# A change to a kernel

A Trainium2 kernel in Tile. Each change is traced through the code before it is run; then its result is given, and at the end why.

## The inputs

From the reference program:

~~~python
D_MODEL = 1024
BATCH = 1
SEQ = 256
DEPTH = 2
GRID_W = 64
CTX_LEN = 256
MLSTM_HEADS = 4
MLSTM_HEAD_DIM = D_MODEL // MLSTM_HEADS
D_MLSTM = MLSTM_HEADS * MLSTM_HEAD_DIM
MLSTM_CHUNK = 64
QK_CONV = 5
N_GATES = 2 * 2 * MLSTM_HEADS
FOURIER_GROUPS = 4
D_FOURIER = D_MODEL
FOURIER_GROUP_DIM = D_FOURIER // FOURIER_GROUPS
D_CONV = D_MODEL
DW_KERNEL = 31
D_FF = 2816
N_BRANCH = 3
D_BRANCH = D_MODEL
ALPHA = (2 * DEPTH) ** 0.25
BETA = (8 * DEPTH) ** -0.25
LN_EPS = 1e-5
IN_SIZES = (D_MLSTM, D_MLSTM, D_MLSTM, N_GATES, D_MLSTM, D_FOURIER, D_CONV, D_CONV, N_BRANCH * D_MODEL)
N_IN = sum(IN_SIZES)
N_QKVG = 3 * D_MLSTM + N_GATES
kernel_name = "hybrid_mlstm_fnet_conformer_prefix_dit"
_drawn_inputs = setup_inputs
def setup_inputs(seed: int = 0) -> dict:
    key = jax.random.key(seed)
    ks = jax.random.split(key, 24)
    nrm = lambda k, s: jax.random.normal(k, s, dtype=jnp.float32)
    i_bias = 0.1 * nrm(ks[10], (DEPTH, 2, 1, MLSTM_HEADS))
    f_bias = jnp.linspace(3.0, 6.0, MLSTM_HEADS, dtype=jnp.float32) + 0.1 * nrm(ks[11], (DEPTH, 2, 1, MLSTM_HEADS))
    return {
        "x": nrm(ks[0], (BATCH, SEQ, D_MODEL)),
        "c": nrm(ks[1], (BATCH, D_MODEL)),
        "ctx": nrm(ks[2], (BATCH, CTX_LEN, D_MODEL)),
        "c_ctx": nrm(ks[3], (D_MODEL,)),
        "w_ada": nrm(ks[4], (DEPTH, D_MODEL, 9 * D_MODEL)) * (0.5 * D_MODEL ** -0.5),
        "b_ada": 0.02 * nrm(ks[5], (DEPTH, 9 * D_MODEL)),
        "ln_g": 1.0 + 0.02 * nrm(ks[6], (DEPTH, 3, D_MODEL)),
        "ln_b": 0.02 * nrm(ks[7], (DEPTH, 3, D_MODEL)),
        "ffn_w1": nrm(ks[8], (DEPTH, 2, D_MODEL, D_FF)) * D_MODEL ** -0.5,
        "ffn_w3": nrm(ks[9], (DEPTH, 2, D_MODEL, D_FF)) * D_MODEL ** -0.5,
        "ffn_w2": nrm(ks[12], (DEPTH, 2, D_FF, D_MODEL)) * (D_FF ** -0.5 * BETA),
        "w_in": nrm(ks[13], (DEPTH, D_MODEL, N_IN)) * D_MODEL ** -0.5,
        "b_gates": jnp.concatenate([i_bias, f_bias], axis=2).reshape(DEPTH, N_GATES),
        "qk_conv_w": nrm(ks[14], (DEPTH, QK_CONV, 2 * D_MLSTM)) * QK_CONV ** -0.5,
        "mh_norm_g": 1.0 + 0.02 * nrm(ks[15], (DEPTH, D_MLSTM)),
        "dw_w": nrm(ks[16], (DEPTH, DW_KERNEL, D_CONV)) * DW_KERNEL ** -0.5,
        "dw_b": 0.02 * nrm(ks[17], (DEPTH, D_CONV)),
        "conv_norm_g": 1.0 + 0.02 * nrm(ks[18], (DEPTH, D_CONV)),
        "conv_norm_b": 0.02 * nrm(ks[19], (DEPTH, D_CONV)),
        "w_branch": nrm(ks[20], (DEPTH, N_BRANCH, D_BRANCH, D_MODEL)) * D_BRANCH ** -0.5,
        "w_out": nrm(ks[21], (DEPTH, D_MODEL, D_MODEL)) * (D_MODEL ** -0.5 * BETA),
    }
def setup_inputs(seed=0):
    import zlib
    import numpy as np
    out = dict(_drawn_inputs(seed))
    spreads = {}
    factors = {'ctx': 2.706,
     'c_ctx': 3.442,
     'b_ada': 5.534,
     'mh_norm_g': 49.999,
     'dw_b': 8.0,
     'conv_norm_g': 38.649,
     'conv_norm_b': 36.773}
    for name, (base, spread) in spreads.items():
        noise = np.random.default_rng([zlib.crc32(name.encode()), seed]).standard_normal(out[name].shape)
        drawn = base * np.exp(spread * noise) if base else spread * noise
        out[name] = jnp.asarray(drawn.astype(out[name].dtype))
    for name, factor in factors.items():
        out[name] = (out[name] * factor).astype(out[name].dtype)
    return out
~~~

## The kernel

This version passes the check below.

~~~python
import math
from contextlib import ExitStack
import numpy as np
import concourse.bass as bass
from concourse import mybir
F32 = mybir.dt.float32
F32R = mybir.dt.float32r
AF = mybir.ActivationFunctionType
ALU = mybir.AluOpType
PSUM = bass.MemoryType.PSUM
L = 2
P = 128
D = 1024
KT = 8
TX = 256
NH = 4
DH = 256
FF = 2816
FT = 22
GROUPS = [range(0, 6), range(6, 14), range(14, 22)]
QKC = 5
DWC = 31
ALPHA = (2 * L) ** 0.25
EPS = 1e-5
GRID_W = 64
C_ADA = 0
C_LNG = 72
C_LNB = 96
C_QK = 120
C_MH = 200
C_DW = 208
C_DWB = 456
C_CNG = 464
C_CNB = 472
C_BG = 480
NPC = 481
T_Q, T_K, T_O, T_F, T_CV, T_CG, T_MG = 0, 8, 16, 24, 32, 40, 48
NST = 72
XR = slice(0, TX)
CR = slice(TX, 2 * TX)
def hybrid_kernel(tc, x, ctx, pos, cc, wada, pcol, w1, w3, w2a, w2b, wst, wv, wg, wbr, wout, dfc, dft, idn, out):
    nc = tc.nc
    es = ExitStack()
    cst = es.enter_context(tc.tile_pool(name="cst", bufs=1))
    wp = es.enter_context(tc.tile_pool(name="wp", bufs=4))
    sp = es.enter_context(tc.tile_pool(name="sp", bufs=1))
    sm = es.enter_context(tc.tile_pool(name="sm", bufs=1))
    mmp = es.enter_context(tc.tile_pool(name="mmp", bufs=4, space=PSUM))
    atp = es.enter_context(tc.tile_pool(name="atp", bufs=4, space=PSUM))
    drp = es.enter_context(tc.tile_pool(name="drp", bufs=1, space=bass.MemoryType.DRAM))
    cnt = [0]
    def nm(s):
        cnt[0] += 1
        return f"{s}_{cnt[0]}"
    def slot(name, w=512, dt=F32):
        return sp.tile([P, 516], dt, tag="S", bufs=NS, name=nm(name))[:, :w]
    def aslot(name, w=512, dt=F32):
        return sp.tile([P, 516], dt, tag="A", bufs=NA, name=nm(name))[:, :w]
    def own(name, bufs, w=512, full=512):
        return sp.tile([P, full], F32, tag=name, bufs=bufs, name=nm(name))[:, :w]
    def small(name, w, bufs=1):
        return sm.tile([P, w], F32, tag=name, bufs=bufs, name=nm(name))
    def bank(pool, name):
        return pool.tile([P, 512], F32, tag="ps", name=nm(name))
    act = nc.scalar.activation
    V = nc.vector
    PE = nc.tensor
    ident = cst.tile([P, P], F32, name="ident")
    nc.sync.dma_start(out=ident, in_=idn)
    sc = cst.tile([P, KT, 32], F32, name="sc")
    cct = cst.tile([P, KT, 2], F32, name="cct")
    nc.sync.dma_start(out=cct, in_=cc)
    pc = cst.tile([P, L, NPC], F32, name="pc")
    onem = cst.tile([P, P], F32, name="onem")
    nc.gpsimd.memset(onem, 1.0 / D)
    ones = cst.tile([P, TX], F32, name="ones")
    nc.gpsimd.memset(ones, 1.0)
    mhalf = cst.tile([P, 8], F32, name="mhalf")
    nc.gpsimd.memset(mhalf, -0.5)
    nc.gpsimd.memset(sc, 0.0)
    act(sc[:, :, 0:2], cct, AF.Silu)
    RT = cst.tile([P, 512], F32, name="RT")
    RM = cst.tile([P, 512], F32, name="RM")
    RMh = cst.tile([P, 512], F32R, name="RMh")
    RMl = cst.tile([P, 512], F32R, name="RMl")
    identr = cst.tile([P, P], F32R, name="identr")
    V.tensor_copy(identr, ident)
    me = cst.tile([P, 2], F32, name="me")
    nc.gpsimd.memset(RT, 0.0)
    nc.gpsimd.memset(RM, 0.0)
    nc.gpsimd.memset(me, 0.0)
    ada = [cst.tile([P, 9, 2, KT], F32, name=f"ada{l}") for l in range(L)]
    mod = [cst.tile([P, 3, 2, 2, KT], F32, name=f"mod{l}") for l in range(L)]
    lng = cst.tile([P, L, 2, 24], F32, name="lng")
    qkw = cst.tile([P, L, 80], F32, name="qkw")
    dww = cst.tile([P, L, 256], F32, name="dww")
    mhg = cst.tile([P, L, KT], F32, name="mhg")
    def col(l, c):
        return pc[:, l, c:c + 1]
    def prep_params():
        for l in range(L):
            V.tensor_scalar(lng[:, l, 0, :], pc[:, l, C_LNG:C_LNG + 24], ALPHA, None, op0=ALU.mult)
            V.tensor_scalar(lng[:, l, 1, :], pc[:, l, C_LNB:C_LNB + 24], ALPHA, None, op0=ALU.mult)
            V.tensor_copy(qkw[:, l, 0:40], pc[:, l, C_QK:C_QK + 40])
            V.tensor_scalar(qkw[:, l, 40:80], pc[:, l, C_QK + 40:C_QK + 80], DH ** -0.5, None, op0=ALU.mult)
            V.tensor_scalar(dww[:, l, 0:248], pc[:, l, C_DW:C_DW + 248], 0.5, None, op0=ALU.mult)
            V.tensor_scalar(mhg[:, l, :], pc[:, l, C_MH:C_MH + 8], 0.5, None, op0=ALU.mult)
    queue = []
    busy = [False]
    def bg(n):
        if busy[0]:
            return
        busy[0] = True
        while n > 0 and queue:
            try:
                next(queue[0])
                n -= 1
            except StopIteration:
                queue.pop(0)
        busy[0] = False
    def flush():
        while queue:
            bg(1)
    rate = [0.0]
    debt = [0.0]
    def tick():
        debt[0] += rate[0]
        n = int(debt[0])
        debt[0] -= n
        bg(n)
    def wchunk(src, w=1024):
        tick()
        with tc.high_priority(offset=PRE):
            raw = wp.tile([P, 1024], F32, tag="raw", bufs=NR, name=nm("raw"))[:, :w]
            nc.sync.dma_start(out=raw, in_=src)
            hi = wp.tile([P, 1024], F32R, tag="hi", bufs=NW, name=nm("whi"))[:, :w]
            lo = wp.tile([P, 1024], F32R, tag="lo", bufs=NW, name=nm("wlo"))[:, :w]
            act(hi, raw, AF.Copy)
            V.tensor_tensor(lo, raw, hi.bitcast(F32), op=ALU.subtract)
        return hi, lo
    def split_into(h, l, src):
        act(h, src, AF.Copy)
        V.tensor_tensor(l, src, h.bitcast(F32), op=ALU.subtract)
    def mm3(ps, W, X, ks, cs, first=True, last=True):
        n = len(ks)
        for i, kt in enumerate(ks):
            wh = W[0][:, i * P:(i + 1) * P]
            wl = W[1][:, i * P:(i + 1) * P]
            xh, xl = X[kt][0][:, cs], X[kt][1][:, cs]
            PE.matmul(ps, wh, xh, start=first and i == 0, stop=False)
            PE.matmul(ps, wh, xl, start=False, stop=False)
            PE.matmul(ps, wl, xh, start=False, stop=last and i == n - 1)
    def proj(tiles, X, nk, T, halves):
        parts = [XR, CR] if halves and T == 512 else [slice(0, T)]
        for r in parts:
            for ps, W, *x_only in tiles:
                if r == XR or not any(x_only):
                    mm3(ps[:, r], W, X, range(nk), r)
    def streams(T):
        return [(0, XR)] if T == TX else [(0, XR), (1, CR)]
    def ada_job(l, v):
        ps = bank(atp, "adaps")
        for kt in range(KT):
            raw = wp.tile([P, 1024], F32, tag="raw", bufs=NR, name=nm("araw"))
            nc.sync.dma_start(out=raw, in_=wada[l, kt * P:(kt + 1) * P, v * D:(v + 1) * D])
            for j in range(4):
                PE.matmul(ps[32 * j:32 * j + 32, 0:256], sc[:, kt, :], raw[:, 256 * j:256 * j + 256],
                          start=kt == 0, stop=kt == KT - 1)
            yield
        rows = own("adar", 1, 256, 256)
        act(rows, ps[:, 0:256], AF.Copy)
        pt = bank(atp, "adat")
        for hf in range(2):
            PE.transpose(pt[:, hf * P:(hf + 1) * P], rows[:, hf * P:(hf + 1) * P], ident)
        view = pt[:, 0:256].rearrange("p (hf j q) -> p j hf q", hf=2, j=4)
        for s in range(2):
            V.tensor_tensor(ada[l][:, v, s, :].rearrange("p (j hf) -> p j hf", hf=2), view[:, :, :, s],
                            pc[:, l, C_ADA + 8 * v:C_ADA + 8 * v + 8].rearrange("p (j hf) -> p j hf", hf=2),
                            op=ALU.add)
        sub, kind = divmod(v, 3)
        if kind == 2 and sub != 1:
            V.tensor_scalar(ada[l][:, v, :, :], ada[l][:, v, :, :], 0.5, None, op0=ALU.mult)
        if kind == 1:
            for s in range(2):
                sh, scl = ada[l][:, v - 1, s, :], ada[l][:, v, s, :]
                A, B = mod[l][:, sub, 0, s, :], mod[l][:, sub, 1, s, :]
                pl, ps_ = (l, sub - 1) if sub else (l - 1, 2)
                g = pc[:, pl, C_LNG + 8 * ps_:C_LNG + 8 * ps_ + 8]
                b = pc[:, pl, C_LNB + 8 * ps_:C_LNB + 8 * ps_ + 8]
                V.scalar_tensor_tensor(A, scl, 1.0, g, op0=ALU.add, op1=ALU.mult)
                V.scalar_tensor_tensor(B, scl, 1.0, b, op0=ALU.add, op1=ALU.mult)
                V.tensor_tensor(B, B, sh, op=ALU.add)
        yield
    def modcol(l, sub, which, s, dt):
        return mod[l][:, sub, which, s, dt:dt + 1]
    def gatecol(l, sub, s, dt):
        return ada[l][:, 3 * sub + 2, s, dt:dt + 1]
    class Norm:
        def __init__(self):
            self.acc = {}
        def add(self, s, y):
            if s not in self.acc:
                a = self.acc[s] = own("acc", 2)
                act(a[:, 256:512], y, AF.Square)
                V.tensor_copy(a[:, 0:256], y)
                return
            a = self.acc[s]
            q = own("sq", 2, 256, 256)
            act(q, y, AF.Square)
            V.tensor_tensor(a[:, 0:256], a[:, 0:256], y, op=ALU.add)
            V.tensor_tensor(a[:, 256:512], a[:, 256:512], q, op=ALU.add)
        def stats(self, s):
            ps = bank(atp, "lnps")
            PE.matmul(ps, onem, self.acc[s], start=True, stop=True)
            tr = own("lnT", 1)
            V.transpose(tr, ps)
            v = tr.rearrange("p (b j) -> p b j", j=32)
            red = small("lnred", 16, 2)
            V.tensor_tensor(red[:, 0:8], v[:, 0:8, 0], v[:, 0:8, 0], op=ALU.mult)
            V.scalar_tensor_tensor(red[:, 8:16], v[:, 8:16, 0], EPS, red[:, 0:8], op0=ALU.add, op1=ALU.subtract)
            rr = small("lnrr", 16, 2)
            nc.gpsimd.tensor_tensor(rr[:, 0:8], red[:, 8:16], mhalf, op=ALU.pow)
            V.scalar_tensor_tensor(rr[:, 8:16], v[:, 0:8, 0], -1.0, rr[:, 0:8], op0=ALU.mult, op1=ALU.mult)
            bc = own("lnbc", 2)
            V.transpose(bc.rearrange("p (b j) -> p b j", j=32), rr.unsqueeze(2).to_broadcast([P, 16, 32]))
            return bc
    def norm_tile(bc, y):
        V.tensor_tensor(y, y, bc[:, 0:256], op=ALU.mult)
        V.tensor_tensor(y, y, bc[:, 256:512], op=ALU.add)
    def new_operand(T):
        return [(slot("opH", T, F32R), slot("opL", T, F32R)) for _ in range(KT)]
    def modulate(src, U, dt, l, sub, s, r):
        u = own("u", 3, 256, 256)
        act(u, src, AF.Identity, scale=modcol(l, sub, 0, s, dt), bias=modcol(l, sub, 1, s, dt))
        split_into(U[dt][0][:, r], U[dt][1][:, r], u)
    def ln_close(bc, s, r, ys, nxt, U):
        for dt in range(KT):
            y = ys[dt][:, r]
            norm_tile(bc, y)
            modulate(y, U, dt, nxt[0], nxt[1], s, r)
    later = []
    def rescale(ys, l, j, T):
        for dt in range(KT):
            y = ys[dt][:, 0:T]
            act(y, y, AF.Identity, scale=lng[:, l, 0, 8 * j + dt:8 * j + dt + 1],
                bias=lng[:, l, 1, 8 * j + dt:8 * j + dt + 1])
    def run_later():
        while later:
            later.pop(0)()
    def ln_output(N, ys, l, j):
        bc = N.stats(0)
        hs = []
        for dt in range(KT):
            y = ys[dt][:, XR]
            norm_tile(bc, y)
            act(y, y, AF.Identity, scale=col(l, C_LNG + 8 * j + dt), bias=col(l, C_LNB + 8 * j + dt))
            if dt % 4 == 3:
                for tt in range(2):
                    ps = bank(atp, "outps")
                    for i in range(4):
                        PE.transpose(ps[:, i * P:(i + 1) * P], ys[dt - 3 + i][:, tt * P:(tt + 1) * P], ident)
                    o = aslot("outs")
                    act(o, ps, AF.Copy)
                    nc.sync.dma_start(out=out[tt * P:(tt + 1) * P, (dt - 3) * P:(dt + 1) * P], in_=o)
    def residual(ps, ys, dt, l, sub, s, r, psr):
        V.scalar_tensor_tensor(ys[dt][:, r], ps[:, psr], gatecol(l, sub, s, dt), ys[dt][:, r],
                               op0=ALU.mult, op1=ALU.add)
    def closing(srcs, ys, l, sub, T, get_chunk, X, ks, nxt, post):
        N = Norm()
        tail = TAIL if T == 512 else 0
        U = None
        for dt in range(KT - tail):
            ps = bank(mmp, "clo")
            mm3(ps[:, 0:T], get_chunk(dt), X, ks, slice(0, T))
            for s, r in streams(T):
                residual(ps, ys, dt, l, sub, s, r, r)
                N.add(s, ys[dt][:, r])
        bcs = {}
        if tail:
            W = {dt: get_chunk(dt) for dt in range(KT - tail, KT)}
            for s, r in streams(T):
                for dt in range(KT - tail, KT):
                    ps = bank(mmp, "clo")
                    mm3(ps[:, 0:256], W[dt], X, ks, r)
                    residual(ps, ys, dt, l, sub, s, r, slice(0, 256))
                    N.add(s, ys[dt][:, r])
                bcs[s] = N.stats(s)
        if nxt is None:
            ln_output(N, ys, l, sub)
            return None
        U = new_operand(T)
        for s, r in streams(T):
            ln_close(bcs[s] if s in bcs else N.stats(s), s, r, ys, nxt, U)
        later.append(lambda: rescale(ys, l, sub, T))
        return U
    def ffn(l, i, X, ys, T, nxt):
        sub = 2 * i
        G = {}
        def gated(fts, halves=False):
            tiles = []
            for ft in fts:
                for n, w in enumerate((w1, w3)):
                    W = ready[ft][n] if ft in ready else wchunk(w[l, i, ft])
                    tiles.append((bank(mmp, "ffps"), W))
                ready.pop(ft, None)
            proj(tiles, X, KT, T, halves)
            for n, ft in enumerate(fts):
                p1, p3 = tiles[2 * n][0], tiles[2 * n + 1][0]
                sg = aslot("sg", T)
                act(sg, p1[:, 0:T], AF.Silu)
                V.tensor_tensor(sg, p3[:, 0:T], sg, op=ALU.mult)
                G[ft] = (aslot("gh", T, F32R), slot("gl", T, F32R))
                split_into(G[ft][0], G[ft][1], sg)
        gated([0, 1], True)
        run_later()
        for ft in range(2, 7):
            gated([ft])
        for gi, grp in enumerate(GROUPS):
            def chunk(dt):
                if gi == 0:
                    return wchunk(w2a[l, i, dt], 768)
                return wchunk(w2b[l, i, gi - 1, dt])
            if gi == 2:
                U = closing(None, ys, l, sub, T, chunk, G, list(grp), nxt, None)
                break
            for dt in range(KT):
                ps = bank(mmp, "w2ps")
                mm3(ps[:, 0:T], chunk(dt), G, list(grp), slice(0, T))
                for s, r in streams(T):
                    residual(ps, ys, dt, l, sub, s, r, r)
            for ft in grp:
                del G[ft]
            for ft in range(grp[-1] + 2, min(grp[-1] + 10, FT)):
                gated([ft])
        return U
    def conv_taps(dst, src, wcols, n, T):
        dv = dst.rearrange("p (s t) -> p s t", t=TX)
        sv = src.rearrange("p (s t) -> p s t", t=TX)
        for j in range(n):
            o = j - n // 2
            if o == 0:
                continue
            a, b = max(0, -o), TX - max(0, o)
            V.scalar_tensor_tensor(dv[:, :, a:b], sv[:, :, a + o:b + o], wcols[:, j:j + 1], dv[:, :, a:b],
                                   op0=ALU.mult, op1=ALU.add)
            yield
    def mixer(l, X, ys, nxt):
        TQ = 512 if l == 0 else TX
        last = l == L - 1
        hs = drp.tile([KT, P, TQ], F32, name=f"hs{l}")
        cs = drp.tile([KT, P, TQ], F32, name=f"cs{l}")
        pg = bank(mmp, "gps")
        first = [(pg, wchunk(wg[l]))]
        early = {}
        for t in (T_K, T_K + 1, T_Q):
            early[t] = bank(mmp, "qk")
            first.append((early[t], wchunk(wst[l, t]), t == T_Q and last))
        proj(first, X, KT, 512, True)
        run_later()
        for dt in range(KT):
            nc.sync.dma_start(out=hs[dt], in_=ys[dt][:, 0:TQ])
        gs = aslot("gs")
        act(gs, pg, AF.Identity, bias=col(l, C_BG))
        lf = aslot("lf")
        mn = aslot("mn")
        act(lf, gs, AF.Abs)
        act(lf, lf, AF.Exp, scale=-1.0)
        act(lf, lf, AF.Ln, bias=ones[:, 0:1])
        V.tensor_scalar(mn, gs, 0.0, None, op0=ALU.min)
        V.tensor_tensor(lf, mn, lf, op=ALU.subtract)
        RF = aslot("RF")
        for s, r in ((1, CR), (0, XR)):
            for d in range(2):
                q = 64 * d
                def rev(ap):
                    return ap[:, ::-1] if d else ap
                V.tensor_tensor_scan(rev(RF[q:q + 4, r]), ones[q + 32:q + 36, :], rev(lf[q + 32:q + 36, r]), 0.0,
                                     op0=ALU.mult, op1=ALU.add)
                V.tensor_tensor(RT[q:q + 4, r], gs[q:q + 4, r], RF[q:q + 4, r], op=ALU.subtract)
                V.tensor_tensor_scan(rev(RM[q:q + 4, r]), rev(RT[q:q + 4, r]), rev(RT[q:q + 4, r]),
                                     0.0 if s else me[q:q + 4, 0:1], op0=ALU.max, op1=ALU.max)
                V.tensor_tensor(RT[q + 32:q + 36, r], RF[q:q + 4, r], RM[q:q + 4, r], op=ALU.add)
                if s:
                    e = r.start if d else r.stop - 1
                    V.tensor_tensor(me[q:q + 4, 0:1], RF[q:q + 4, e:e + 1], RM[q:q + 4, e:e + 1], op=ALU.add)
                    V.tensor_copy(me[q:q + 4, 1:2], RF[q:q + 4, e:e + 1])
        pt = bank(atp, "gt")
        for tt in range(4):
            PE.transpose(pt[:, tt * P:(tt + 1) * P], RT[:, tt * P:(tt + 1) * P], ident)
        pv = pt.rearrange("p (t d q) -> p t d q", t=4, d=2)
        acol = small("acol", 32).rearrange("p (t d h) -> p t d h", t=4, d=2)
        enm = small("enm", 32).rearrange("p (t d h) -> p t d h", t=4, d=2)
        V.tensor_copy(acol, pv[:, :, :, 0:4])
        act(enm, pv[:, :, :, 32:36], AF.Exp, scale=-1.0)
        split_into(RMh, RMl, RM)
        E = small("E", 8)
        idv = ident.rearrange("p (d q) -> p d q", d=2)[:, :, 0:4]
        V.tensor_scalar(E.rearrange("p (d h) -> p d h", d=2), idv, me[:, 1:2], None, op0=ALU.mult)
        pe = bank(atp, "pe")
        PE.matmul(pe[:, 0:8], ones[:, 0:P], E, start=True, stop=True)
        fend = small("fend", 8)
        V.tensor_copy(fend, pe[:, 0:8])
        actx = small("actx", 16).rearrange("p (t d h) -> p t d h", t=2, d=2)
        for t in range(2):
            V.tensor_tensor(actx[:, t], acol[:, 2 + t], fend.rearrange("p (d h) -> p d h", d=2), op=ALU.add)
        NC = Norm()
        def conv_job(dt):
            pcv = bank(mmp, "cv")
            proj([(pcv, wchunk(wst[l, T_CV + dt]))], X, KT, TQ, False)
            yield
            pcg = bank(mmp, "cg")
            proj([(pcg, wchunk(wst[l, T_CG + dt]))], X, KT, TQ, False)
            yield
            z = own("cz", 1, TQ)
            act(z, pcg[:, 0:TQ], AF.Tanh, scale=0.5)
            V.scalar_tensor_tensor(z, z, 1.0, pcv[:, 0:TQ], op0=ALU.add, op1=ALU.mult)
            y = own("cy", 1, TQ)
            wc = dww[:, l, 31 * dt:31 * dt + 31]
            act(y, z, AF.Identity, scale=wc[:, 15:16], bias=col(l, C_DWB + dt))
            for n, _ in enumerate(conv_taps(y, z, wc, DWC, TQ)):
                if n % 2:
                    yield
            for s, r in streams(TQ):
                NC.add(s, y[:, r])
            nc.sync.dma_start(out=cs[dt], in_=y)
            yield
        for dt in range(KT):
            queue.append(conv_job(dt))
        rate[0] = 136.0 / 60
        Ha = [slot("ha", TQ) for _ in range(KT)]
        Vt = {}
        def qk_tile(t, tile, T):
            if t + tile in early:
                ps = early.pop(t + tile)
            else:
                ps = bank(mmp, "qk")
                proj([(ps, wchunk(wst[l, t + tile]))], X, KT, T, False)
            o = slot("qk", T)
            w = qkw[:, l, 5 * (t + tile):5 * (t + tile) + 5]
            act(o, ps[:, 0:T], AF.Identity, scale=w[:, 2:3])
            for _ in conv_taps(o, ps[:, 0:T], w, QKC, T):
                pass
            return o
        def v_pair(hp):
            Ws = [wchunk(wv[l, hp, c]) for c in range(4)]
            for t0 in (0, 2):
                pss = [bank(mmp, "v") for _ in range(2)]
                for kt in range(KT):
                    wh, wl = (w[:, (kt % 2) * 512:(kt % 2) * 512 + 512] for w in Ws[kt // 2])
                    for ps, tt in zip(pss, (t0, t0 + 1)):
                        xh, xl = (a[:, tt * P:(tt + 1) * P] for a in X[kt])
                        PE.matmul(ps, xh, wh, start=kt == 0, stop=False)
                        PE.matmul(ps, xh, wl, start=False, stop=False)
                        PE.matmul(ps, xl, wh, start=False, stop=kt == KT - 1)
                for ps, tt in zip(pss, (t0, t0 + 1)):
                    v = slot("v", 516)
                    vv = v.rearrange("p (h e) -> p h e", h=2)
                    act(vv[:, :, 0:256], ps.rearrange("p (h e) -> p h e", h=2), AF.Copy)
                    V.tensor_scalar(vv[:, :, 256:258], vv[:, :, 0:2], 1.0, 1.0, op0=ALU.min, op1=ALU.max)
                    Vt[2 * hp, tt] = v[:, 0:257]
                    Vt[2 * hp + 1, tt] = v[:, 258:515]
        def attend(h, s, qT, kT, so):
            c0 = TX * s
            def scores(k0):
                ps = bank(atp, "pS")
                for st in range(2):
                    for kt in range(2):
                        PE.matmul(ps[:, st * 256:(st + 1) * 256], kT[kt][:, k0 + st * P:k0 + (st + 1) * P],
                                  qT[kt][:, c0:c0 + 256], start=kt == 0, stop=kt == 1)
                return ps
            pS = scores(c0)
            pC = scores(TX) if s == 0 else None
            lay = [[(0, 0, 256), (256, 128, 128)], [(0, 0, 128), (128, 0, 256)]]
            Pm, Pc = [], []
            for d in range(2):
                pb = bank(atp, "pb")
                pick = identr[:, 64 * d + h:64 * d + h + 1].to_broadcast([P, P])
                PE.matmul(pb[:, 0:256], pick, RMh[:, c0:c0 + 256], start=True, stop=False)
                PE.matmul(pb[:, 0:256], pick, RMl[:, c0:c0 + 256], start=False, stop=True)
                if s == 0:
                    w = aslot("pc")
                    for st in range(2):
                        act(w[:, st * 256:(st + 1) * 256], pb[:, 0:256], AF.Exp, scale=-1.0,
                            bias=actx[:, st, d, h:h + 1])
                    V.tensor_tensor(w, pC, w, op=ALU.mult)
                    Pc.append(w)
                pm = aslot("pm", 384)
                for st, (c, t, n) in enumerate(lay[d]):
                    act(pm[:, c:c + n], pb[:, t:t + n], AF.Exp, scale=-1.0, bias=acol[:, 2 * s + st, d, h:h + 1])
                    dc = c + (st * P - t)
                    sgn = -1 if d else 1
                    nc.gpsimd.affine_select(pm[:, dc:dc + P], pm[:, dc:dc + P], pattern=[[sgn, P]],
                                            compare_op=ALU.is_ge, fill=0.0, base=0, channel_multiplier=-sgn)
                    V.tensor_tensor(pm[:, c:c + n], pS[:, st * 256 + t:st * 256 + t + n], pm[:, c:c + n], op=ALU.mult)
                Pm.append(pm)
            hh = aslot("hh")
            for tt in range(2):
                ho = hh[:, tt * 256:(tt + 1) * 256]
                rc = small("rc", 2, 4)
                for d in range(2):
                    pn = bank(atp, "pn")
                    terms = []
                    for st, (c, t, n) in enumerate(lay[d]):
                        if t <= tt * P < t + n:
                            cc_ = c + tt * P - t
                            terms.append((Pm[d][:, cc_:cc_ + P], Vt[h, 2 * s + st]))
                    if s == 0:
                        for st in range(2):
                            terms.append((Pc[d][:, st * 256 + tt * P:st * 256 + (tt + 1) * P], Vt[h, 2 + st]))
                    for n, (a, b) in enumerate(terms):
                        PE.matmul(pn[:, 0:257], a, b, start=n == 0, stop=n == len(terms) - 1)
                    act(rc[:, d:d + 1], pn[:, 256:257], AF.Abs)
                    V.tensor_scalar(rc[:, d:d + 1], rc[:, d:d + 1], enm[:, 2 * s + tt, d, h:h + 1], None, op0=ALU.max)
                    V.reciprocal(rc[:, d:d + 1], rc[:, d:d + 1])
                    if d == 0:
                        act(ho, pn[:, 0:256], AF.Copy, scale=rc[:, 0:1])
                    else:
                        V.scalar_tensor_tensor(ho, pn[:, 0:256], rc[:, 1:2], ho, op0=ALU.mult, op1=ALU.add)
                st6 = small("st6", 6, 4)
                mv = small("mv", 2, 4)
                V.bn_stats(st6, ho)
                V.bn_aggr(mv, st6)
                rs = small("rs", 2, 4)
                V.tensor_scalar(rs[:, 0:1], mv[:, 1:2], EPS, None, op0=ALU.add)
                nc.gpsimd.tensor_tensor(rs[:, 1:2], rs[:, 0:1], mhalf[:, 0:1], op=ALU.pow)
                V.tensor_scalar(ho, ho, mv[:, 0:1], rs[:, 1:2], op0=ALU.subtract, op1=ALU.mult)
            pT = bank(atp, "pT")
            for vt in range(2):
                for tt in range(2):
                    PE.transpose(pT[:, vt * 256 + tt * P:vt * 256 + tt * P + P],
                                 hh[:, tt * 256 + vt * P:tt * 256 + vt * P + P], ident)
            for vt in range(2):
                V.tensor_tensor(Ha[2 * h + vt][:, c0:c0 + 256], pT[:, vt * 256:(vt + 1) * 256],
                                so[vt][:, c0:c0 + 256], op=ALU.mult)
        for h in range(NH):
            kT = [qk_tile(T_K, 2 * h + i, 512) for i in range(2)]
            if h % 2 == 0:
                v_pair(h // 2)
            qT = [qk_tile(T_Q, 2 * h + i, TQ) for i in range(2)]
            so = []
            for i in range(2):
                dt = 2 * h + i
                ps = bank(mmp, "o")
                proj([(ps, wchunk(wst[l, T_O + dt]))], X, KT, TQ, False)
                o = slot("so", TQ)
                act(o, ps[:, 0:TQ], AF.Tanh, scale=0.5)
                act(o, o, AF.Identity, scale=mhg[:, l, dt:dt + 1], bias=mhg[:, l, dt:dt + 1])
                so.append(o)
            for s, r in reversed(streams(TQ)):
                attend(h, s, qT, kT, so)
        merged = [None] * KT
        def branch(b, H):
            for dt in range(KT):
                pm_ = bank(mmp, "mg")
                proj([(pm_, wchunk(wst[l, T_MG + 8 * b + dt]))], X, KT, TQ, False)
                th = aslot("th", TQ)
                act(th, pm_[:, 0:TQ], AF.Tanh, scale=0.5)
                pb_ = bank(mmp, "br")
                proj([(pb_, wchunk(wbr[l, b, dt]))], H, KT, TQ, False)
                if b == 0:
                    merged[dt] = slot("mrg", TQ)
                    V.scalar_tensor_tensor(merged[dt], th, 1.0, pb_[:, 0:TQ], op0=ALU.add, op1=ALU.mult)
                else:
                    V.scalar_tensor_tensor(th, th, 1.0, pb_[:, 0:TQ], op0=ALU.add, op1=ALU.mult)
                    V.tensor_tensor(merged[dt], merged[dt], th, op=ALU.add)
        def operand_of(src):
            U = []
            for dt in range(KT):
                U.append((slot("opH", TQ, F32R), slot("opL", TQ, F32R)))
                split_into(U[dt][0], U[dt][1], src[dt])
            return U
        branch(0, operand_of(Ha))
        del Ha
        def table(src, w):
            raw = aslot("tabr", w)
            nc.sync.dma_start(out=raw, in_=src)
            t = (aslot("tabh", w, F32R), aslot("tabl", w, F32R))
            split_into(t[0], t[1], raw)
            return t
        chan = table(dfc, 512)
        time = [table(dft[:, k, :], 516) for k in range(2)]
        cosr = aslot("cosr")
        nc.sync.dma_start(out=cosr.rearrange("p (k t) -> p k t", k=2), in_=dft[:, :, 0:TX])
        mid = aslot("mid")
        nc.gpsimd.memset(mid, 0.0)
        Hb = [None] * KT
        for g in range(4):
            fT = []
            for i in range(2):
                ps = bank(mmp, "f")
                proj([(ps, wchunk(wst[l, T_F + 2 * g + i]))], X, KT, TQ, False)
                f = (aslot("fh", TQ, F32R), aslot("fl", TQ, F32R))
                split_into(f[0], f[1], ps[:, 0:TQ])
                fT.append(f)
            Hb[g] = (slot("opH", TQ, F32R), slot("opL", TQ, F32R))
            Hb[4 + g] = (slot("opH", TQ, F32R), slot("opL", TQ, F32R))
            for s, r in streams(TQ):
                pq = []
                ps = bank(atp, "pq")
                for tt in range(2):
                    o = ps[:, tt * 256:(tt + 1) * 256]
                    for ct in range(2):
                        fh, fl = (a[:, s * TX + tt * P:s * TX + (tt + 1) * P] for a in fT[ct])
                        ch, cl = (a[:, ct * 256:(ct + 1) * 256] for a in chan)
                        PE.matmul(o, fh, ch, start=ct == 0, stop=False)
                        PE.matmul(o, fh, cl, start=False, stop=False)
                        PE.matmul(o, fl, ch, start=False, stop=ct == 1)
                for tt in range(2):
                    o = ps[:, tt * 256:(tt + 1) * 256]
                    t = aslot("pq", 512, F32R)
                    hi, lo = t[:, 0:256], t[:, 256:512]
                    V.tensor_copy(mid[:, (2 * s + tt) * P + 32 * g:(2 * s + tt) * P + 32 * g + 1], o[:, P:P + 1])
                    act(hi[:, 0:P], o[:, 0:P], AF.Copy)
                    act(hi[:, P:256], o[:, P:256], AF.Copy, scale=-1.0)
                    V.tensor_tensor(lo[:, 0:P], o[:, 0:P], hi[:, 0:P].bitcast(F32), op=ALU.subtract)
                    V.scalar_tensor_tensor(lo[:, P:256], o[:, P:256], -1.0, hi[:, P:256].bitcast(F32),
                                           op0=ALU.mult, op1=ALU.subtract)
                    z = t.bitcast(F32).rearrange("p (a b) -> p a b", a=2)[:, :, P:P + 1]
                    nc.gpsimd.memset(z, 0.0)
                    pq.append((hi, lo))
                ps = bank(atp, "hb")[:, 0:TX + 2]
                n = 0
                for tt in range(2):
                    for part in range(2):
                        ph, pl = (a[:, part * P:(part + 1) * P] for a in pq[tt])
                        ch, cl = (a[:, part * 258:(part + 1) * 258] for a in time[tt])
                        PE.matmul(ps, ph, ch, start=n == 0, stop=False)
                        PE.matmul(ps, ph, cl, start=False, stop=False)
                        PE.matmul(ps, pl, ch, start=False, stop=n == 3)
                        n += 1
                fwd, bwd = ps[:, 0:TX], ps[:, 1:TX + 1][:, ::-1]
                split_into(Hb[g][0][:, r], Hb[g][1][:, r], fwd)
                split_into(Hb[4 + g][0][:, r], Hb[4 + g][1][:, r], bwd)
        ps = bank(atp, "mid")
        for s, r in streams(TQ):
            for tt in range(2):
                PE.matmul(ps[:, r], mid[:, (2 * s + tt) * P:(2 * s + tt + 1) * P], cosr[:, tt * 256:(tt + 1) * 256],
                          start=tt == 0, stop=tt == 1)
        rows = (aslot("midh", TQ, F32R), aslot("midl", TQ, F32R))
        split_into(rows[0], rows[1], ps[:, 0:TQ])
        for g in range(4):
            for part in range(2):
                nc.sync.dma_start(out=Hb[4 + g][part][0:1, :].bitcast(F32),
                                  in_=rows[part][32 * g:32 * g + 1, :].bitcast(F32))
        branch(1, Hb)
        del Hb
        flush()
        rate[0] = 0.0
        bcs = [NC.stats(s) for s, r in streams(TQ)]
        Hc = []
        for dt in range(KT):
            y = aslot("cn", TQ)
            nc.sync.dma_start(out=y, in_=cs[dt])
            for s, r in streams(TQ):
                norm_tile(bcs[s], y[:, r])
            act(y, y, AF.Silu, scale=col(l, C_CNG + dt), bias=col(l, C_CNB + dt))
            hc = (slot("opH", TQ, F32R), slot("opL", TQ, F32R))
            split_into(hc[0], hc[1], y)
            Hc.append(hc)
        branch(2, Hc)
        del Hc
        M = []
        ys = []
        for dt in range(KT):
            m = (slot("opH", TQ, F32R), slot("opL", TQ, F32R))
            act(m[0], merged[dt], AF.Copy, scale=0.5)
            V.scalar_tensor_tensor(m[1], merged[dt], 0.5, m[0].bitcast(F32), op0=ALU.mult, op1=ALU.subtract)
            M.append(m)
            merged[dt] = None
            y = slot("y", TQ)
            nc.sync.dma_start(out=y, in_=hs[dt])
            ys.append(y)
        U = closing(None, ys, l, 1, TQ, lambda dt: wchunk(wout[l, dt]), M, range(KT), nxt, None)
        return U, ys
    U = new_operand(512)
    ys = [slot("y") for _ in range(KT)]
    ready = {}
    for half in range(2):
        ps = bank(atp, "adaps")
        for kt in range(KT):
            raw = wp.tile([P, 1024], F32, tag="raw", bufs=NR, name=nm("araw"))
            nc.sync.dma_start(out=raw.rearrange("p (v c) -> p v c", v=2),
                              in_=wada[0, kt * P:(kt + 1) * P, 0:2 * D].rearrange("k (v c) -> k v c", v=2)
                              [:, :, 512 * half:512 * half + 512])
            for j in range(4):
                PE.matmul(ps[32 * j:32 * j + 32, 0:256], sc[:, kt, :], raw[:, 256 * j:256 * j + 256],
                          start=kt == 0, stop=kt == KT - 1)
        if half == 0:
            nc.sync.dma_start(out=pc, in_=pcol)
        k4 = slice(4 * half, 4 * half + 4)
        dts = range(4 * half, 4 * half + 4)
        for dt in dts:
            nc.sync.dma_start(out=ys[dt][:, XR], in_=x[:, dt, :])
            nc.sync.dma_start(out=ys[dt][:, CR], in_=ctx[:, dt, :])
            p = own("sq", 2, 256, 256)
            nc.sync.dma_start(out=p, in_=pos[:, dt, :])
            V.tensor_tensor(ys[dt][:, XR], ys[dt][:, XR], p, op=ALU.add)
        rows = own("adar", 1, 256, 256)
        act(rows, ps[:, 0:256], AF.Copy)
        pt = bank(atp, "adat")
        for hf in range(2):
            PE.transpose(pt[:, hf * P:(hf + 1) * P], rows[:, hf * P:(hf + 1) * P], ident)
        view = pt[:, 0:256].rearrange("p (hf v j q) -> p v j hf q", hf=2, v=2, j=2)
        for v in range(2):
            bias = pc[:, 0, C_ADA + 8 * v + 4 * half:C_ADA + 8 * v + 4 * half + 4]
            for s in range(2):
                V.tensor_tensor(ada[0][:, v, s, k4].rearrange("p (j hf) -> p j hf", hf=2), view[:, v, :, :, s],
                                bias.rearrange("p (j hf) -> p j hf", hf=2), op=ALU.add)
        for s in range(2):
            V.tensor_scalar(mod[0][:, 0, 0, s, k4], ada[0][:, 1, s, k4], 1.0, None, op0=ALU.add)
            V.tensor_copy(mod[0][:, 0, 1, s, k4], ada[0][:, 0, s, k4])
        for dt in dts:
            for s, r in streams(512):
                modulate(ys[dt][:, r], U, dt, 0, 0, s, r)
        ready[half] = [wchunk(w[0, 0, half]) for w in (w1, w3)]
    for dt in range(KT):
        act(ys[dt], ys[dt], AF.Copy, scale=ALPHA)
    prep_params()
    queue.extend(ada_job(0, v) for v in range(2, 9))
    rate[0] = 1.0
    U = ffn(0, 0, U, ys, 512, (0, 1))
    flush()
    rate[0] = 0.0
    U, ys = mixer(0, U, ys, (0, 2))
    queue.extend(ada_job(1, v) for v in range(9))
    rate[0] = 1.25
    U = ffn(0, 1, U, ys, 512, (1, 0))
    flush()
    U = ffn(1, 0, U, ys, 512, (1, 1))
    U, ys = mixer(1, U, ys, (1, 2))
    ffn(1, 1, U, ys, TX, None)
    es.close()
NS = 41
NA = 13
NR = 4
NW = 5
PRE = 200
HP = 300
TAIL = 4
def _tiles(w, cols):
    *lead, K, M = w.shape
    n = len(lead)
    a = w.reshape(*lead, K // P, P, M // cols, cols)
    a = a.transpose(*range(n), n + 2, n + 1, n, n + 3)
    return np.ascontiguousarray(a).reshape(*lead, M // cols, P, K // P * cols)
def _cols(a):
    *lead, K = a.shape
    a = a.reshape(*lead, K // P, P)
    return np.moveaxis(a, -1, 0)
def _sincos(rows, cols, d):
    quarter = d // 4
    f = np.float32
    omega = f(1.0) / (f(10000.0) ** (np.arange(quarter, dtype=f) / f(quarter)))
    r = np.arange(rows, dtype=f)[:, None] * omega
    c = np.arange(cols, dtype=f)[:, None] * omega
    re = np.concatenate([np.sin(r), np.cos(r)], axis=-1)
    ce = np.concatenate([np.sin(c), np.cos(c)], axis=-1)
    emb = np.concatenate([np.broadcast_to(re[:, None, :], (rows, cols, d // 2)),
                          np.broadcast_to(ce[None, :, :], (rows, cols, d // 2))], axis=-1)
    return emb.reshape(rows * cols, d).astype(f)
def _feature_major(a):
    return np.ascontiguousarray(a.T.reshape(KT, P, -1).transpose(1, 0, 2))
def layout(i):
    i = {k: np.asarray(v) for k, v in i.items()}
    a = {}
    a["x"] = _feature_major(i["x"][0])
    a["ctx"] = _feature_major(i["ctx"][0])
    a["pos"] = _feature_major(_sincos(TX // GRID_W, GRID_W, D))
    a["cc"] = np.ascontiguousarray(np.stack([_cols(i["c"][0]), _cols(i["c_ctx"])], axis=-1))
    a["wada"] = np.ascontiguousarray(i["w_ada"])
    pc = np.zeros((P, L, NPC), np.float32)
    pc[:, :, C_ADA:C_ADA + 72] = _cols(i["b_ada"])
    pc[:, :, C_LNG:C_LNG + 24] = _cols(i["ln_g"]).reshape(P, L, 24)
    pc[:, :, C_LNB:C_LNB + 24] = _cols(i["ln_b"]).reshape(P, L, 24)
    pc[:, :, C_QK:C_QK + 80] = _cols(i["qk_conv_w"]).transpose(0, 1, 3, 2).reshape(P, L, 80)
    pc[:, :, C_MH:C_MH + 8] = _cols(i["mh_norm_g"])
    pc[:, :, C_DW:C_DW + 248] = _cols(i["dw_w"]).transpose(0, 1, 3, 2).reshape(P, L, 248)
    pc[:, :, C_DWB:C_DWB + 8] = _cols(i["dw_b"])
    pc[:, :, C_CNG:C_CNG + 8] = _cols(i["conv_norm_g"])
    pc[:, :, C_CNB:C_CNB + 8] = _cols(i["conv_norm_b"])
    g = np.zeros((L, D, P), np.float32)
    for n in range(4):
        pc[32 * n:32 * n + 4, :, C_BG] = i["b_gates"][:, 4 * n:4 * n + 4].T
        g[:, :, 32 * n:32 * n + 4] = i["w_in"][:, :, 3 * D + 4 * n:3 * D + 4 * n + 4]
    a["pcol"] = pc
    a["w1"] = _tiles(i["ffn_w1"], P)
    a["w3"] = _tiles(i["ffn_w3"], P)
    w2 = i["ffn_w2"]
    a["w2a"] = _tiles(w2[:, :, 0:6 * P], P)
    a["w2b"] = np.ascontiguousarray(_tiles(w2[:, :, 6 * P:].reshape(L, 2, 2, 8 * P, D), P))
    w_in = i["w_in"]
    o = 3 * D + 16
    keep = [w_in[:, :, 0:2 * D], w_in[:, :, o:]]
    a["wst"] = np.concatenate([_tiles(w, P) for w in keep], axis=1)
    v = w_in[:, :, 2 * D:3 * D].reshape(L, 4, 2, P, 2, 512)
    a["wv"] = np.ascontiguousarray(v.transpose(0, 4, 1, 3, 2, 5)).reshape(L, 2, 4, P, 1024)
    a["wg"] = _tiles(g, P)[:, 0]
    k = np.arange(P)
    own = np.concatenate([256 * q + k for q in range(4)] + [256 * q + np.where(k, 256 - k, P) for q in range(4)])
    wb = np.array(i["w_branch"])
    wb[:, 1] = wb[:, 1, own]
    a["wbr"] = _tiles(wb, P)
    a["wout"] = _tiles(i["w_out"], P)
    n = np.arange(TX)
    ang = 2 * math.pi * ((n[:, None] * n[None, :]) % TX) / TX
    cos, sin = (f(ang).astype(np.float32) / np.float32(16) for f in (np.cos, np.sin))
    a["dfc"] = np.concatenate([cos[:, 0:P + 1], sin[:, 1:P]], axis=1).reshape(2, P, 256).transpose(1, 0, 2).reshape(P, 512)
    tab = np.concatenate([cos, cos[:, 0:2], sin, sin[:, 0:2]], axis=1)
    a["dft"] = tab.reshape(2, P, 516).transpose(1, 0, 2)
    a["idn"] = np.eye(P, dtype=np.float32)
    return {k: np.ascontiguousarray(v) for k, v in a.items()}
NAMES = ["x", "ctx", "pos", "cc", "wada", "pcol", "w1", "w3", "w2a", "w2b", "wst", "wv", "wg", "wbr", "wout", "dfc",
         "dft", "idn"]
def kernel(**inputs):
    import concourse.bacc as bacc
    from concourse.bass_utils import run_bass_kernel_spmd
    from concourse.tile import TileContext
    arrays = {f"in_{k}_dram": v for k, v in layout(inputs).items()}
    nc = bacc.Bacc("TRN2", target_bir_lowering=False, num_devices=1)
    aps = []
    for k in NAMES:
        v = arrays[f"in_{k}_dram"]
        aps.append(nc.dram_tensor(f"in_{k}_dram", v.shape, mybir.dt.from_np(v.dtype), kind="ExternalInput").ap())
    o = nc.dram_tensor("out_0_dram", (TX, D), F32, kind="ExternalOutput").ap()
    with TileContext(nc) as tc:
        hybrid_kernel(tc, *aps, o)
    r = run_bass_kernel_spmd(nc, [arrays], core_ids=[0])
    return r.results[0]["out_0_dram"].reshape(1, TX, D)
~~~

## The check

Each version is built for the chip and then run in the instruction-level simulator with its race detector on. The run must end, and the outputs must be finite and agree with the reference within bounds. A version can fail by a data race, a semaphore race, a deadlock, NaN or inf, wrong values, a read of memory that it has not written, or a refusal by the build. The simulator fills memory that was never written with NaN and refuses most reads of bytes that still belong to an earlier tile. Tile gives a tile its slot at its first write; tiles of one tag take their slots in the order in which the code first writes them, while other ready work may be reordered; a deadlock over slots is found when the kernel is built. The race detector takes semaphore waits and drains, with what follows from them, as order. Queue order serves between TensorE's matmuls and transposes, except in the row-tile case below; on another engine it does not order a compute instruction's write after an earlier compute instruction's read, whatever the distance. It also counts as data races, when nothing orders them, two engines on one PSUM bank and 32-partition quadrant, reads included; two matmuls from different row tiles of one tiling mode into one bank and quadrant; and two Pool instructions in which different Q7 cores both read or both write the same 16 partitions, the cores being counted from each operand's start partition. A wait on an engine's compute instruction covers its earlier compute instructions. Most reads of SBUF or PSUM bytes last written under another tensor's name are refused, padding included.

## Change 1, to the kernel above

~~~diff
--- before.py
+++ after.py
@@ -71,6 +71,7 @@
     cct = cst.tile([P, KT, 2], F32, name="cct")
     nc.sync.dma_start(out=cct, in_=cc)
     pc = cst.tile([P, L, NPC], F32, name="pc")
+    pw = aslot("pw", 272).rearrange("p (k c) -> p k c", k=4)
     onem = cst.tile([P, P], F32, name="onem")
     nc.gpsimd.memset(onem, 1.0 / D)
     ones = cst.tile([P, TX], F32, name="ones")
@@ -311,7 +312,7 @@
                 V.tensor_tensor(sg, p3[:, 0:T], sg, op=ALU.mult)
                 G[ft] = (aslot("gh", T, F32R), slot("gl", T, F32R))
                 split_into(G[ft][0], G[ft][1], sg)
-        gated([0, 1], True)
+        gated([0, 1], not ready)
         run_later()
         for ft in range(2, 7):
             gated([ft])
@@ -677,6 +678,8 @@
     ready = {}
     for half in range(2):
         ps = bank(atp, "adaps")
+        k4 = slice(4 * half, 4 * half + 4)
+        dts = range(4 * half, 4 * half + 4)
         for kt in range(KT):
             raw = wp.tile([P, 1024], F32, tag="raw", bufs=NR, name=nm("araw"))
             nc.sync.dma_start(out=raw.rearrange("p (v c) -> p v c", v=2),
@@ -685,16 +688,18 @@
             for j in range(4):
                 PE.matmul(ps[32 * j:32 * j + 32, 0:256], sc[:, kt, :], raw[:, 256 * j:256 * j + 256],
                           start=kt == 0, stop=kt == KT - 1)
-        if half == 0:
-            nc.sync.dma_start(out=pc, in_=pcol)
-        k4 = slice(4 * half, 4 * half + 4)
-        dts = range(4 * half, 4 * half + 4)
-        for dt in dts:
-            nc.sync.dma_start(out=ys[dt][:, XR], in_=x[:, dt, :])
-            nc.sync.dma_start(out=ys[dt][:, CR], in_=ctx[:, dt, :])
-            p = own("sq", 2, 256, 256)
-            nc.sync.dma_start(out=p, in_=pos[:, dt, :])
-            V.tensor_tensor(ys[dt][:, XR], ys[dt][:, XR], p, op=ALU.add)
+            if half == 0 and kt == 0:
+                nc.sync.dma_start(out=pw, in_=pos)
+                nc.sync.dma_start(out=pc, in_=pcol)
+            if kt % 2:
+                dt = 4 * half + kt // 2
+                nc.sync.dma_start(out=ys[dt][:, XR], in_=x[:, dt, :])
+                nc.sync.dma_start(out=ys[dt][:, CR], in_=ctx[:, dt, :])
+                yv = ys[dt][:, XR].rearrange("p (r c) -> p r c", c=GRID_W)
+                pv = pw[:, dt, 0:4].unsqueeze(2) if half == 0 else pw[:, dt - 4, 4:4 + GRID_W].unsqueeze(1)
+                V.tensor_tensor(yv, yv, pv.to_broadcast([P, 4, GRID_W]), op=ALU.add)
+            if half == 1 and kt in (3, 7):
+                ready[1].append(wchunk((w1, w3)[kt // 4][0, 0, 1]))
         rows = own("adar", 1, 256, 256)
         act(rows, ps[:, 0:256], AF.Copy)
         pt = bank(atp, "adat")
@@ -712,7 +717,9 @@
         for dt in dts:
             for s, r in streams(512):
                 modulate(ys[dt][:, r], U, dt, 0, 0, s, r)
-        ready[half] = [wchunk(w[0, 0, half]) for w in (w1, w3)]
+        if half == 0:
+            ready[0] = [wchunk(w[0, 0, 0]) for w in (w1, w3)]
+            ready[1] = []
     for dt in range(KT):
         act(ys[dt], ys[dt], AF.Copy, scale=ALPHA)
     prep_params()
@@ -755,9 +762,7 @@
     c = np.arange(cols, dtype=f)[:, None] * omega
     re = np.concatenate([np.sin(r), np.cos(r)], axis=-1)
     ce = np.concatenate([np.sin(c), np.cos(c)], axis=-1)
-    emb = np.concatenate([np.broadcast_to(re[:, None, :], (rows, cols, d // 2)),
-                          np.broadcast_to(ce[None, :, :], (rows, cols, d // 2))], axis=-1)
-    return emb.reshape(rows * cols, d).astype(f)
+    return np.concatenate([re.T.reshape(4, P, rows), ce.T.reshape(4, P, cols)], axis=2).transpose(1, 0, 2).astype(f)
 def _feature_major(a):
     return np.ascontiguousarray(a.T.reshape(KT, P, -1).transpose(1, 0, 2))
 def layout(i):
@@ -765,7 +770,7 @@
     a = {}
     a["x"] = _feature_major(i["x"][0])
     a["ctx"] = _feature_major(i["ctx"][0])
-    a["pos"] = _feature_major(_sincos(TX // GRID_W, GRID_W, D))
+    a["pos"] = _sincos(TX // GRID_W, GRID_W, D)
     a["cc"] = np.ascontiguousarray(np.stack([_cols(i["c"][0]), _cols(i["c_ctx"])], axis=-1))
     a["wada"] = np.ascontiguousarray(i["w_ada"])
     pc = np.zeros((P, L, NPC), np.float32)
~~~

### Trace

1. The hunks, in diff order.
   - A new `pw = aslot("pw", 272)` viewed as `[P, 4, 68]` (tag "A", pool `sp`).
   - `gated([0, 1], True)` becomes `gated([0, 1], not ready)`.
   - `k4` and `dts` move above the `kt` loop.
   - The `pcol` load, the `x`/`ctx` loads and the position add move inside the `kt` loop. The position operand now comes from `pw`, not from tag "sq" tiles.
   - `ready[1]` is filled by two `wchunk` calls at half 1, `kt` 3 and 7 (tags "raw", "hi", "lo"). `ready[0]` is still filled after half 0.
   - `_sincos` returns a compact table, and `a["pos"]` takes it directly.

2. The table's shape and content. `d=1024`, so `quarter=256`. `re` is (4, 512) and `ce` is (64, 512). `re.T.reshape(4, P, rows)` is (4, 128, 4), with feature f at [f//128, f%128]. `ce.T.reshape(4, P, cols)` is (4, 128, 64). The concatenation on axis 2 gives (4, 128, 68), and the transpose gives (128, 4, 68). The old embedding held `re` in features 0..511 and `ce` in 512..1023, which are feature tiles 0..3 and 4..7. `nc.dram_tensor` takes its shape from the array, so `pos` is `[128, 4, 68]` in float32 and matches the `pw` view: 4 × 68 = 272.

3. Are rows and columns put on the right tokens? `yv` views 256 tokens as r=4, c=64, so token = 64r + c, as in the old `reshape(rows * cols, d)`. At half 0, `kt` 1, 3, 5, 7 give `dt` 0, 1, 2, 3, and `pw[:, dt, 0:4].unsqueeze(2)` is `[P, 4, 1]`, broadcast over c: the row term. At half 1 the same trips give `dt` 4..7, and `pw[:, dt - 4, 4:68].unsqueeze(1)` is `[P, 1, 64]`, broadcast over r: the column term. Every `dt` gets exactly one add, with the same addends as before, so the values agree.

4. Is the operand legal? VectorE reads two SBUF inputs, both starting at partition 0, and writes SBUF in fp32. Each has a partition dim and two free dims; a zero step sits in the last or the middle dim. `stats` already uses `rr.unsqueeze(2).to_broadcast([P, 16, 32])`. The size-1 middle dim is the same broadcast in another position. The output is exactly the in-place input pattern, so there is no shifted overlap. The Trainium skill's page on VectorE warns of hangs when two SBUF inputs start in different quadrants; both start in quadrant 0 here.

5. Who writes `pw` before its first read? `nc.sync.dma_start(out=pw, in_=pos)` stands at half 0, `kt` 0, and writes all 272 columns. The first read is at half 0, `kt` 1. The last is half 1, `kt` 7, columns 4..67 of k=3. All reads lie in the written range and under that name. The DMA-to-VectorE dependency is a tracked read after write. `aslot` is defined above the new line, and `NA` is a module global set before any call.

6. Can `pw` starve tag "A"? There are 13 slots. `pw` takes one at its DMA. The next writer of tag "A" is `sg` in `gated`, after both halves in code. The last reader of `pw` needs only `ys[7]` and `pw`, neither depending on a later "A" tile, so its slot returns. When group 0's matmuls are issued, seven `gh` tiles (ft 0 to 6) are live plus a short-lived `sg`, well under 13 even with `pw`. SBUF does not grow, since the tag already has 13 slots of width 516.

7. Do moved loads lose a producer? `pc` is loaded at half 0, `kt` 0. Its first readers are the `bias` adds after the half-0 loop and then `prep_params`. `ys[dt]` gets both halves by DMA before `modulate` and before the `ALPHA` scale. At the end of half 0, `dts` is 0..3 and all four are loaded by `kt` 7; at half 1, 4..7 likewise. Good on both trips.

8. Weights for ft 1. `ready[1] = []` is set at the end of half 0, before the first append. At half 1, `kt`=3 gives `(w1, w3)[0]` and `kt`=7 gives `(w1, w3)[1]`; index `[0, 0, 1]` is ft 1. `gated` reads `ready[ft][n]` with n=0 for `w1` and n=1 for `w3`, so the order matches. No third trip appends, since only 3 and 7 qualify.

9. Can the earlier chunks deadlock raw, hi or lo? Live hi/lo pairs: two after half 0, three after `kt` 3, four after `kt` 7, against `NW`=5, the same peak of four as before. `raw` has 4 slots. The half-1 sequence is four ada raws, a weight raw, four ada raws, a weight raw. An ada raw is released by PE matmuls that need only `sc`, the DMA and the `atp` bank. A weight raw is released by the ScalarE copy and VectorE subtract, which need a free hi and lo; there is one. Neither waits for anything later. `tick()` adds a rate of 0, so no background job intrudes. The high priority may pull these forward, but first writes within the tag keep code order.

10. `not ready`. At ffn(0, 0) `ready` has keys 0 and 1, so the argument is False and is evaluated before the pops. `proj` then has one part `slice(0, 512)`. `x_only` is empty, so `any` is False and every tile runs. Each matmul covers 512 fp32 columns, one 2 KiB bank, as `gated([ft])` does. Start falls on the first and stop on the last matmul of the one group in that bank. Later calls see an empty dict and get True, as before.

11. PSUM for the four tiles: `mmp` has 4 banks and `gated([0, 1])` takes exactly 4, then evacuates them by `sg` and the multiply. The following `gated([2])` takes a bank after p1 of ft 0 is read. Its second hi waits for the first chunk's matmuls, which come earlier in PE order. No cycle arises.

12. The removed "sq" tiles: `Norm.add` still makes tag "sq" with the same bufs and width, and no wait anywhere rested on the removed ones. Names `pv`, `yv` and the inner `dt` are locals of `hybrid_kernel`; `mixer` assigns its own `pv`, and later `for dt` loops rebind `dt`.

13. Weighing: no fault was met. The riskiest new access is the read of `pw` through a middle-dim broadcast at half 1, long after its DMA. It is closed by the full-range write `nc.sync.dma_start(out=pw, in_=pos)` and by the index `dt - 4` with 4:68. The order of weight chunks is closed by `ready[1] = []` and the four live pairs against five slots. The forecast is that the version passes.

Verdict before the run: it passes the check (chance of passing: 92 in 100).

### Result

The version passed the check.

## Why change 1 passed

A near version read memory that it had not written, or went out of bounds:

~~~text
RuntimeError: Attempt to read data for sbuf tensor pw_1_81 (id: 10) accessed memory that's uninitialized
~~~

From that version to this one:

~~~diff
--- before.py
+++ after.py
@@ -689,4 +689,7 @@
                 PE.matmul(ps[32 * j:32 * j + 32, 0:256], sc[:, kt, :], raw[:, 256 * j:256 * j + 256],
                           start=kt == 0, stop=kt == KT - 1)
+            if half == 0 and kt == 0:
+                nc.sync.dma_start(out=pw, in_=pos)
+                nc.sync.dma_start(out=pc, in_=pcol)
             if kt % 2:
                 dt = 4 * half + kt // 2
@@ -696,7 +699,4 @@
                 pv = pw[:, dt, 0:4].unsqueeze(2) if half == 0 else pw[:, dt - 4, 4:4 + GRID_W].unsqueeze(1)
                 V.tensor_tensor(yv, yv, pv.to_broadcast([P, 4, GRID_W]), op=ALU.add)
-            if half == 0 and kt == 1:
-                nc.sync.dma_start(out=pw, in_=pos)
-                nc.sync.dma_start(out=pc, in_=pcol)
             if half == 1 and kt in (3, 7):
                 ready[1].append(wchunk((w1, w3)[kt // 4][0, 0, 1]))
~~~

The fragile place is the first read of `pw`. On half 0, `kt` 1, `pv = pw[:, dt, 0:4].unsqueeze(2)` with `dt` 0 feeds `V.tensor_tensor(yv, yv, pv.to_broadcast([P, 4, GRID_W]), op=ALU.add)`. The only writer of `pw` is `nc.sync.dma_start(out=pw, in_=pos)`. Here it stands under `if half == 0 and kt == 0:`, one trip earlier in the code, and it fills all 4 × 68 = 272 columns. Tile therefore records a read after a write and makes the add wait for the load.

The near version issued the same load under `if half == 0 and kt == 1:`, below the add of that trip. The `dt` 0 add then preceded the only write, so Tile had no writer for it to wait for, and the load could only be a later write. The message names `pw_1_81` as uninitialized, which fits that tile. The message does not name the instruction; the `dt` 0 add is the likely one, as the first read in code order.

The `pc` load moved too, but its first readers come after the half-0 loop in both versions, so it plays no part. The deciding rule comes from the code order and the check's statement on unwritten memory, and the message agrees. What the near version would produce on a chip was not run.

The trace in hindsight. The forecast was right. Step 5 decided it: it named the writer, the full 272-column range and the first read one trip later. Steps 2 and 3 matter as well, since a swapped row and column view would have passed the memory check with wrong values. The result settles, for the build and the simulator, the broadcast over the size-1 middle dim in step 4, the slots of tags "A", "raw", "hi" and "lo" in steps 6 and 9, and the four banks of `mmp` in step 11. No step rested on left-out lines.

To carry over. When a load is moved into a loop that also reads its tile, run the first trip that reads and check that the load stands above that read in code order, because Tile cannot make a read wait for a write that comes later.
